# A change to a kernel

A Trainium2 kernel in raw Bass. Each change is traced through the code before it is run; then its result is given, and at the end why.

## The inputs

From the reference program:

~~~python
D_MODEL = 1024
BATCH = 1
SEQ = 512
DEPTH = 2
DEC_BATCH = 1
DEC_SEQ = 512
PAST_LEN = 128
N_MIXERS = 2
RMS_EPS = 1e-6
NEG_BIG = -1e30
A_GROUPS = ((128, 1), (512, 4), (2048, 16))
A_HEADS = 8
A_HEAD_DIM = 128
A_GROUP_WIDTH = A_HEADS * A_HEAD_DIM
A_BRANCH = A_GROUP_WIDTH
A_IN = len(A_GROUPS) * 3 * A_GROUP_WIDTH + A_BRANCH
ALIBI_MAX_EXP = 8.0
B_HEADS = 16
B_NOPE = 64
B_ROPE = 32
B_V = 64
B_Q_LORA = 384
B_KV_LORA = 256
B_BRANCH = B_HEADS * B_V
B_IN = B_Q_LORA + B_KV_LORA + B_ROPE + B_BRANCH
ROPE_THETA = 10000.0
Q_BLOCK = 128
kernel_name = "hybrid_dilated_mla_encoder"
_drawn_inputs = setup_inputs
def setup_inputs(seed: int = 0) -> dict:
    key = jax.random.key(seed)
    ks = jax.random.split(key, 13)
    n_a = (DEPTH + 1) // 2
    n_b = DEPTH // 2
    f32 = jnp.float32
    def nrm(k, shape, scale):
        return jax.random.normal(k, shape, f32) * scale
    return {
        "x_prompt": nrm(ks[0], (BATCH, SEQ, D_MODEL), 1.0),
        "x_sample": nrm(ks[1], (DEC_BATCH, DEC_SEQ, D_MODEL), 1.0),
        "norm_g": 1.0 + nrm(ks[2], (DEPTH, D_MODEL), 0.01),
        "a_w_in": nrm(ks[3], (n_a, D_MODEL, A_IN), D_MODEL ** -0.5),
        "a_w_out": nrm(ks[4], (n_a, A_BRANCH, D_MODEL), A_BRANCH ** -0.5),
        "b_w_in": nrm(ks[5], (n_b, D_MODEL, B_IN), D_MODEL ** -0.5),
        "b_q_norm_g": 1.0 + nrm(ks[6], (n_b, B_Q_LORA), 0.01),
        "b_w_q_up": nrm(ks[7], (n_b, B_Q_LORA, B_HEADS * (B_NOPE + B_ROPE)), B_Q_LORA ** -0.5),
        "b_kv_norm_g": 1.0 + nrm(ks[8], (n_b, B_KV_LORA), 0.01),
        "b_w_kv_up": nrm(ks[9], (n_b, B_KV_LORA, B_HEADS * (B_NOPE + B_V)), B_KV_LORA ** -0.5),
        "b_w_out": nrm(ks[10], (n_b, B_BRANCH, D_MODEL), B_BRANCH ** -0.5),
        "final_norm_g": 1.0 + nrm(ks[11], (D_MODEL,), 0.01),
    }
def setup_inputs(seed=0):
    import zlib
    import numpy as np
    out = dict(_drawn_inputs(seed))
    spreads = {}
    factors = {'norm_g': 8.0, 'b_q_norm_g': 8.0, 'b_kv_norm_g': 8.0, 'final_norm_g': 5.65}
    for name, (base, spread) in spreads.items():
        noise = np.random.default_rng([zlib.crc32(name.encode()), seed]).standard_normal(out[name].shape)
        drawn = base * np.exp(spread * noise) if base else spread * noise
        out[name] = __import__('jax').numpy.asarray(drawn.astype(out[name].dtype))
    for name, factor in factors.items():
        out[name] = (out[name] * factor).astype(out[name].dtype)
    return out
~~~

## The kernel

This version passes the check below. Parts that the changes do not touch are left out, as marked.

~~~python
from contextlib import ExitStack
import concourse.bass as bass
from concourse import mybir
F32 = mybir.dt.float32
F32R = mybir.dt.float32r
ALU = mybir.AluOpType
ACT = mybir.ActivationFunctionType
AX = mybir.AxisListType
P = 128
D = 1024
KT = D // P
S = 512
NB = 2
QT = S // P
NT = NB * QT
HALF = D // 2
RMS_EPS = 1e-6
A_HEADS = 8
A_DIM = 128
A_SCALE = float(A_DIM) ** -0.5
HI, LO = 0, 1
# ... lines 22 to 28 left out
LOW = {w: n for n, w in enumerate(("a11", "s2", "a12", "s3", "s1", "a22", "s4"))}
# ... lines 30 to 33 left out
QUARTER = {"a11": (0, 0), "a12": (0, 1), "a21": (1, 0), "a22": (1, 1)}
# ... lines 35 to 38 left out
KH = KT // 2
# ... lines 40 to 93 left out
def pair_steps(r, order):
# ... lines 95 to 97 left out
    own = {
# ... lines 99 to 118 left out
for k_first in range(KH):
    FIRST_PAIR += [("scale", k_first), ("turn_tokens", 1, k_first)]
    FIRST_PAIR += [("rows", "t2", k_first - 1)] if k_first else [("lo", 0, "a12")]
FIRST_PAIR += [("rows", "t2", KH - 1), ("snap", 0), ("hi", 0, "s2"), ("lo", 0, "s2"), ("hi", 0, "s3"), ("hi", 0, "s1"),
               ("hi", 0, "a22"), ("load", 1, "a11"), ("product", 0, "p2")]
FIRST_PAIR += turn_tokens(2) + [("lo", 0, "s3"), ("lo", 0, "s1")] + [("rows", "t1", j) for j in range(QT)]
FIRST_PAIR += [("load", 1, "a12"), ("hi", 1, "a11"), ("product", 0, "p6")]
FIRST_PAIR += turn_tokens(3) + [("rows", "t4", j) for j in range(QT)] + [
# ... lines 127 to 130 left out
                                ("hi", 1, "a12"), ("hi", 1, "s1"), ("hi", 1, "s2"), ("lo", 1, "a11"), ("product", 0, "p4")]
FIRST_PAIR += turn_tokens(6) + [("sum", 0, "c21"), ("take", 0, "c21"), ("hi", 1, "a22"), ("product", 0, "p3"),
                                ("sum", 0, "c12"), ("mix", 1, "s4"), ("lo", 1, "s2"), ("lo", 1, "a12"), ("take", 0, "c12")]
# ... lines 134 to 141 stand in the diff
             "p7": [("fetch", 3), ("half", 0), ("group", 0)], "p5": [("fetch", 4), ("half", 1), ("group", 1)],
             "p4": [("fetch", 5)], "p3": []}
    out = []
    for s in pair_steps(NPAIR - 1, PRODUCTS):
        if s[0] == "product" and out:
            out += after[out_p]
        if s[0] == "product":
            out_p = s[2]
        if not (s[0] in ("load", "mix", "hi", "lo") and s[1] == NPAIR):
            out += [s]
# ... lines 152 to 160 stand in the diff
TAIL += [("part", t, 2) for t in FIVE]
for t_tail in range(2 * NT):
    if t_tail > 4:
        TAIL += [("part", t_tail, u) for u in range(3)]
    TAIL += [("part", t_tail, 3), ("rest", t_tail)]
    if t_tail % 2:
# ... lines 167 to 172 stand in the diff
assert [s for s in HEAD if s in TURNERS_A] == TURNERS_A
assert [s for s in TAIL if s in TURNERS_A] == TURNERS_A[:9]
TOKEN_TURNS = 28
# ... lines 176 to 206 left out
def stage_a(nc, io, X, after, ident, minus_half, x_loaded, x_at):
    with ExitStack() as ctx:
        def sb(name, shape, dt=F32):
            return ctx.enter_context(nc.sbuf_tensor(name, shape, dt))
        def sem(name):
            return ctx.enter_context(nc.semaphore(name))
        at = {"X": x_at}
        for name, size in (("hT", 7 * 2 * KH * S * 4), ("store", 2 * (3 * NB * S + 2 * S) * 4), ("w_low", 7 * KH * P * 4)):
            at[name] = -(-nc.sbuf_base // 32) * 32
            sb(f"{name}_place", [P, size // 4])
        def over(name, at, shape, dt):
            return nc.alloc_sbuf_tensor_at(name, shape, dt, offset=at)
        hT = [over(f"hT_{o}", at["hT"] + n * 4 * KH * S * 2, [P, 2, KH * S], F32R) for n, o in enumerate(TOKENS)]
        hT_raw = [over(f"hT_raw_{o}", at["hT"] + n * 4 * KH * S * 2, [P, 2, KH * S], F32) for n, o in enumerate(TOKENS)]
        wide = 3 * NB * S
        store, store_raw = (over(f"store{n}", at["store"], [P, 2 * (wide + 2 * S)], dt)
                            for n, dt in (("", F32R), ("_raw", F32)))
        vT = sb("vT", [P, S])
        gate = sb("gate", [P, NB, S])
        bias = sb("bias", [P, 8 * P])
# ... lines 227 to 232 left out
        rstd = sb("rstd", [P, NT])
# ... lines 234 to 261 left out
        rstd_ready = sem("rstd_ready")
# ... lines 263 to 265 left out
        raw_loaded = {q: sem(f"raw_loaded_{q}") for q in QUARTER}
        bias_loaded = sem("bias_loaded")
        mixed = sem("mixed")
        w_hi = {q: sem(f"w_hi_{q}") for q in LOW}
        w_split = {q: sem(f"w_split_{q}") for q in LOW}
# ... lines 271 to 278 left out
        turned = sem("turned")
# ... lines 280 to 294 left out
        group_loaded = [sem(f"group_loaded{i}") for i in range(len(GROUPS))]
        group_hi = sem("group_hi")
        group_split = [sem(f"group_split{i}") for i in range(2)]
        own_hi = sem("own_hi")
        own_split = sem("own_split")
# ... lines 300 to 305 stand in the diff
            if w == "a22":
                return w_late[:, :]
            return w_low[:, LOW["s2" if w == "a21" else w], :]
        def rows(half, b, j):
            return X[:, b * QT + j, half * HALF:(half + 1) * HALF]
        def raw_of(h, r, w):
            if is_first(h) and r == 0 and w in ("a11", "a12"):
                return part3[:, :] if w == "a11" else part2[:, :]
            return raw(w)
        def tokens(part, o, k):
            return hT[TOKENS.index(o)][:, part, k * S:(k + 1) * S]
        def group(u, part, width=KH * S):
# ... lines 318 to 334 left out
        def _(sp):
            def load(h, r, q):
                m, half = QUARTER[q]
                if not (is_first(h) and r == 0):
                    if q == "a22":
                        sp.wait_ge(w_split["a22"], pair_no(h, r))
# ... lines 341 to 346 left out
                sp.dma_start(raw_of(h, r, q), src.rearrange("o p c -> (o p) c")).then_inc(raw_loaded[q], 16)
            def fetch(u):
# ... lines 349 to 365 left out
            def body(h, steps):
                for s in steps:
# ... lines 368 to 374 left out
                    elif s[0] == "gated":
                        b = s[1]
                        sp.wait_ge(y_ready, h * 2 - 1 + b)
                        dst = io["y_heads"][bass.ds(h - 1, 1), b].rearrange("o p c -> (o p) c")
                        sp.dma_start(dst, gate[:, b, :]).then_inc(y_stored, 16)
            load(0, 0, "a11")
            sp.dma_start(g_row, io["norm_g"][0].partition_broadcast(P)).then_inc(g_loaded, 16)
            for i in range(QT, NT):
                load_rows(sp, io, X, x_loaded, i)
# ... lines 384 to 391 left out
            body(A_HEADS, TAIL[:TAIL.index(("part", 0, 0))])
            sp.wait_ge(sum_taken, A_HEADS * SUMS_OF_HEAD)
            for i in range(QT):
                load_rows(sp, io, X, x_loaded, i)
# ... lines 396 to 401 stand in the diff
                cols = slice(b * QT, (b + 1) * QT)
                pool.wait_ge(mean_ready, b + 1)
                pool.tensor_tensor(rstd[:, cols], ms[:, cols], minus_half[:, cols], ALU.pow).then_inc(rstd_ready, 1)
            def mix(w):
                if w == "s3":
                    pool.wait_ge(raw_loaded["a11"], 16)
                    pool.wait_ge(raw_loaded["a21"], 16)
                elif w == "s1":
                    pool.wait_ge(raw_loaded["a22"], 16)
                elif w == "s4":
                    pool.wait_ge(raw_loaded["a12"], 16)
# ... lines 413 to 415 left out
                pool.tensor_tensor(raw(w), raw_of(0, 0, one), raw_of(0, 0, two), op).then_inc(mixed, 1)
            def split(h, r, w):
                pool.wait_ge(w_hi[w], pair_no(h, r) + 1)
                if w == "s1":
                    pool.wait_ge(mixed, 4 * pair_no(h, r) + 3)
                pool.tensor_tensor(weight(LO, w), raw(w), weight(HI, w), ALU.subtract).then_inc(w_split[w], 1)
            def split_group(u):
                width = group_width(u)
                pool.wait_ge(group_hi, GROUPS_SPLIT.index(u) + 1)
                pool.tensor_tensor(group(u, LO, width), group_raw(u, width), group(u, HI, width),
                                   ALU.subtract).then_inc(group_split[0], 1)
            def take(h, r, c):
# ... lines 428 to 434 left out
                pool.tensor_tensor(lo, src, hi, ALU.subtract).then_inc(qk_lo, 1)
            def body(h, steps):
                for s in steps:
                    if s[0:2] == ("rows", "t4"):
                        j = s[2]
                        pool.wait_ge(row_sum, 2 * QT)
                        pool.tensor_tensor(row_sums[:, 3, j, :], rows(1, 0, j), row_sums[:, 0, j, :],
                                           ALU.subtract).then_inc(row_diff, 1)
# ... lines 443 to 446 left out
                    elif s[0] == "gate":
                        e, g = gate_e[:, s[1], :], gate[:, s[1], :]
                        pool.wait_ge(chained, h * len(CHAIN) + CHAIN.index(f"gate{s[1]}b") + 1)
                        pool.tensor_tensor(g, g, e, ALU.mult).then_inc(gate_ready, 1)
# ... lines 451 to 458 left out
            for j in range(QT):
                pool.wait_ge(rows_scaled, 2 * QT + j + 1)
                pool.tensor_tensor(row_sums[:, 1, j, :], rows(1, 1, j), rows(0, 1, j), ALU.subtract).then_inc(row_diff, 1)
# ... lines 462 to 468 left out
            pool.tensor_tensor(after["rstd"][:, 0:QT], after["ms"][:, 0:QT], minus_half[:, 0:QT],
                               ALU.pow).then_inc(rstd_ready, 1)
            pool.wait_ge(rstd_ready, NB + 1)
        @block.scalar
        def _(act):
            def square(i):
                act.wait_ge(x_loaded[i], 16)
                act.activation(store_raw[:, i * D:(i + 1) * D], X[:, i, :], ACT.Square, accum_out=ss[:, i:i + 1]).then_inc(squared, 1)
            def turn_tokens(n, k):
                at = n * KH + k
                act.wait_ge(turned, at + 1)
                act.activation(tokens(HI, TURNED_FIRST[n], k), norm_ps[at % 4][:, :], ACT.Copy).then_inc(turn_hi, 1)
            def split(h, r, w):
                n = pair_no(h, r)
                if w in QUARTER:
                    act.wait_ge(raw_loaded[w], 16 * (n + 1))
# ... lines 485 to 490 left out
                act.activation(weight(HI, w), raw_of(h, r, w), ACT.Copy).then_inc(w_hi[w], 1)
            def snap(h, r):
                act.wait_ge(product_done, product_no(h, r, "p1") + 1)
                if r == 0 and not is_first(h):
                    act.wait_ge(turned, turn_no(h - 1, ("v_turn", 1, 0)) + 1)
# ... lines 496 to 499 left out
                act.activation(part1[:, :], x_ps[:, :], ACT.Copy).then_inc(snapped, 1)
# ... lines 501 to 505 left out
            def first_output(h, r):
                act.wait_ge(product_done, product_no(h, r, "p2") + 1)
                ps = x_ps[:, :]
                if r < 3:
# ... lines 510 to 516 left out
                    act.activation(dst, ps, ACT.Copy).then_inc(qk_hi, 1)
# ... lines 518 to 551 left out
            def weigh_probs(h, b):
                act.wait_ge(scattered, h + 1)
                for g in range(2):
                    for t in range(QT):
                        scale = wt_blk[:, b, t:t + 1] if g == 0 else wt[:, 1, b, t:t + 1]
# ... lines 557 to 564 left out
            def turn(h, s, dst):
                act.wait_ge(turned, turn_no(h, s) + 1)
                act.activation(dst, turn_ps[turn_slot(s)][:, :], ACT.Copy).then_inc(turn_hi, 1)
# ... lines 568 to 625 left out
        def _(dve):
# ... lines 627 to 630 left out
            def scale(i, cols):
                dve.scalar_tensor_tensor(X[:, i, cols], X[:, i, cols], rstd[:, i:i + 1], g_row[:, cols], ALU.mult,
                                         ALU.mult).then_inc(rows_scaled, 1)
# ... lines 634 to 716 left out
            def edge_scores(rows, slot):
                for i, t in enumerate((0, QT - 1)):
                    half = rows[:, t, i * P:(i + 1) * P].rearrange("p (s j w) -> p s j w", s=2, j=QT)
# ... lines 720 to 728 left out
            def block_scores(h, n):
# ... lines 730 to 733 left out
                rows = prob[:, 0, b]
# ... lines 735 to 756 left out
            def maxima(h, g, b):
# ... lines 758 to 760 left out
                dve.tensor_scalar(negmax[:, g, b, :], st, -A_SCALE, None, ALU.mult).then_inc(negmax_ready, 1)
# ... lines 762 to 767 left out
            def joint_softmax(h):
# ... lines 769 to 771 left out
                dve.tensor_tensor(fac[:, 1], st_dil[:, :, :, 0], joint[:], ALU.subtract).then_inc(fac_in, 1)
# ... lines 773 to 778 left out
                dve.tensor_tensor(wt[:, 1], fac[:, 1], den[:, 1], ALU.mult).then_inc(weights_ready, 1)
            def turn(h, s, dst, hi):
                dve.wait_ge(turn_hi, turn_no(h, s) + 1)
                dve.tensor_tensor(dst, turn_ps[turn_slot(s)][:, :], hi, ALU.subtract).then_inc(turn_taken, 1)
            def split_group(u):
                width = group_width(u)
                dve.wait_ge(group_hi, GROUPS_SPLIT.index(u) + 1)
                dve.tensor_tensor(group(u, LO, width), group_raw(u, width), group(u, HI, width),
                                  ALU.subtract).then_inc(group_split[1], 1)
            def body(h, steps):
                for s in steps:
                    if s[0] == "turn_tokens":
                        turn_tokens(s[1], s[2])
                    elif s[0] == "scale":
                        if s[1] == 0:
                            dve.wait_ge(rstd_ready, 2)
# ... lines 795 to 824 left out
                    elif s[0] == "turn":
                        turn(h, s, pT[LO][:, s[2] % 2, :], pT[HI][:, s[2] % 2, :])
                    elif s[0] == "gated":
# ... lines 828 to 830 left out
                        dve.tensor_tensor(gate[:, b, :], o_ps[:, :], gate[:, b, :], ALU.mult).then_inc(y_ready, 1)
                    elif s[0] == "own":
                        b = s[1]
                        dve.wait_ge(own_hi, b + 1)
                        dve.tensor_tensor(out_rows(LO, A_HEADS - 1, b), gate[:, b, :], out_rows(HI, A_HEADS - 1, b),
                                          ALU.subtract).then_inc(own_split, 1)
                    elif s[0] == "rest":
                        t = s[1]
                        i, half = divmod(t, 2)
                        cols = slice(half * HALF, (half + 1) * HALF)
                        dve.wait_ge(out_done, t + 1)
# ... lines 842 to 847 stand in the diff
                                          ALU.add).then_inc(mean_ready, 1)
            rate(0)
            dve.wait_ge(rstd_ready, 1)
            dve.wait_ge(g_loaded, 16)
            for half in range(2):
                for i in range(QT):
                    scale(i, slice(half * HALF, (half + 1) * HALF))
# ... lines 855 to 860 left out
            body(A_HEADS, TAIL)
        @block.tensor
        def _(pe):
            def turn_tokens(n, k):
# ... lines 865 to 883 left out
                ins.then_inc(turned, 1)
            def product(h, r, p):
# ... lines 886 to 888 left out
                pe.wait_ge(w_split[w], n + 1)
# ... lines 890 to 919 left out
            def turn(h, s, tiles):
                at = turn_no(h, s)
                pe.wait_ge(turn_taken, at - 1)
                for i, tile in enumerate(tiles):
                    ins = pe.transpose(turn_ps[turn_slot(s)][:, i * P:(i + 1) * P], tile, ident[:, :])
                ins.then_inc(turned, 1)
# ... lines 926 to 1006 left out
            def output(t, heads):
                i, half = divmod(t, 2)
                b, j = divmod(i, QT)
                for h in heads:
# ... lines 1011 to 1016 left out
                    if h == 0 and t >= 5:
                        pe.wait_ge(out_taken, t - 4)
# ... lines 1019 to 1022 left out
                if heads[-1] == A_HEADS - 1:
                    ins.then_inc(out_done, 1)
# ... lines 1025 to 1046 left out
            body(A_HEADS, TAIL)
B_HEADS = 16
B_PAIRS = B_HEADS // 2
B_NOPE, B_ROPE, B_V = 64, 32, 64
B_QK = B_NOPE + B_ROPE
B_SCALE = float(B_QK) ** -0.5
CQ, CKV = 384, 256
KQ, KKV = CQ // P, CKV // P
GATES = (3, 4, 5, 6, 0, 1, 2, 7)
def stage_b_in(nc, io, X, after, ident, minus_half, keep):
    cT, kT, gateT = keep["cT"], keep["kT"], keep["gateT"]
    with ExitStack() as ctx:
        def sb(name, shape, dt=F32):
            return ctx.enter_context(nc.sbuf_tensor(name, shape, dt))
        def sem(name):
            return ctx.enter_context(nc.semaphore(name))
        hT = [sb(f"hTb{s}", [P, KT, NB * S], F32R) for s in "hl"]
        w = [sb(f"wb{s}", [P, KT * (CKV + B_ROPE) + KT * P], F32R) for s in "hl"]
        scratch = gateT[:].rearrange("p m t -> p (m t)")
        scaled_x = scratch[:, 0:QT * D].rearrange("p (j d) -> p j d", j=QT)
        early, rope_parts, rope_sum = keep["rope_table"], keep["rope_parts"], keep["rope_sum"]
        rope, table = early[:, 0:2 * S].rearrange("p (a t) -> p a t", a=2), early[:, 2 * S:3 * S]
        raw = scratch[:, QT * D:QT * D + KT * CQ]
        g_col = sb("gb_col", [P, KT])
        gq_col = sb("gq_col", [P, KQ])
        gkv_col = sb("gkv_col", [P, KKV])
        rope_tab = sb("rope_tab", [P, 2, QT, B_ROPE // 2])
        key_rope = scratch[:, 7 * D:8 * D].rearrange("p (i c) -> p i c", i=NT)
        spare = raw[:, KT * (CKV + B_ROPE):]
        rot = spare[:, 0:4 * QT * B_ROPE // 2].rearrange("p (m j c) -> p m j c", m=4, j=QT)
        kr_raw = spare[:, 4 * QT * B_ROPE // 2:4 * QT * B_ROPE // 2 + NT * B_ROPE].rearrange("p (i c) -> p i c", i=NT)
        ss, ms, rstd = after["ss"], after["ms"], after["rstd"]
# ... lines 1079 to 1083 left out
        raw_loaded = sem("b_raw_loaded")
        mean_ready = sem("b_mean_ready")
        rstd_ready = sem("b_rstd_ready")
        x_scaled = sem("b_x_scaled")
        turned = sem("b_turned")
        turn_hi = sem("b_turn_hi")
        turn_taken = sem("b_turn_taken")
        w_hi = sem("b_w_hi")
        w_split = sem("b_w_split")
# ... lines 1093 to 1110 left out
        ktiles = (KQ, KKV)
        TQ, TKV = NORM_TURNS, NORM_TURNS + NB * KQ
        TR = TKV + NB * KKV
        gate_at = (KT * widths[1], 0)
        first_q = slice(KT * P, KT * P + KQ * 2 * P)
        first_kv = slice(KT * P + KQ * 2 * P, KT * P + (KQ + KKV) * 2 * P)
# ... lines 1117 to 1121 left out
        def latent(c, i):
            wide, j = (CQ, CKV)[c], i % QT
            if i < QT:
                return early[:, j * wide:(j + 1) * wide]
            at = c * QT * CQ + j * wide
            return scratch[:, at:at + wide]
# ... lines 1128 to 1134 stand in the diff
            def load_gate(n):
                sp.dma_start(gateT[:, n, :], io["b_w_gate"][n]).then_inc(graw_loaded[n], 16)
            sp.wait_ge(w_split, KT)
            sp.dma_start(raw[:, 0:KT * widths[1]], io["b_w_ckv"]).then_inc(raw_loaded, 16)
            sp.wait_ge(turned, NORM_TURNS)
            load_gate(3)
            sp.dma_start(keep["raw_kv"][:, :], io["b_w_kv"][0]).then_inc(next_loaded, 16)
            sp.dma_start(keep["raw_q"][:, :], io["b_w_q"][0]).then_inc(next_loaded, 16)
            sp.wait_ge(w_split, 2 * KT)
# ... lines 1144 to 1147 left out
            sp.wait_ge(turned, TR)
            for n in range(3):
                load_gate(n)
            sp.wait_ge(turned, TR + NB)
            load_gate(7)
            sp.dma_start(table[:, :], io["rope_dim"]).then_inc(table_loaded, 16)
            sp.wait_ge(next_loaded, 32)
        @block.gpsimd
        def _(pool):
            cols = slice(QT, 2 * QT)
            pool.wait_ge(mean_ready, 1)
            pool.tensor_tensor(rstd[:, cols], ms[:, cols], minus_half[:, cols], ALU.pow).then_inc(rstd_ready, 1)
            pool.memset(key_rope, 0.0).then_inc(zeroed, 1)
            pool.wait_ge(zeroed, 1)
            for k in range(KT):
                cols = slice(k * CQ, (k + 1) * CQ)
                pool.wait_ge(w_hi, k + 1)
                pool.tensor_tensor(w[LO][:, cols], raw[:, cols], w[HI][:, cols], ALU.subtract).then_inc(w_split, 1)
            for n in range(2 * NT):
                c, i = divmod(n, NT)
                pool.wait_ge(lat_mean, n + 1)
                pool.tensor_tensor(stat[:, 2, c, i:i + 1], stat[:, 1, c, i:i + 1], minus_half[:, 0:1],
                                   ALU.pow).then_inc(lat_rstd, 1)
            for g in range(2, KT):
                pool.wait_ge(g_hi, g + 1)
                pool.tensor_tensor(gw_all(LO, g), gateT[:, GATES[g], :], gw_all(HI, g),
                                   ALU.subtract).then_inc(g_split_next, 1)
                if g == 4:
                    for n, (raw_first, cols) in enumerate(((keep["raw_q"], first_q), (keep["raw_kv"], first_kv))):
                        pool.wait_ge(first_hi, n + 1)
                        pool.tensor_tensor(w[LO][:, cols], raw_first[:, :], w[HI][:, cols],
                                           ALU.subtract).then_inc(first_split, 1)
            part = rope[B_NOPE:B_QK]
            pool.wait_ge(rope_parts, 1)
            pool.tensor_tensor(part[:, 0], part[:, 0], part[:, 1], ALU.add).then_inc(rope_sum, 1)
            pool.wait_ge(rope_sum, 1)
# ... lines 1184 to 1190 stand in the diff
                act.wait_ge(turned, n + 1)
                if scale is None:
                    act.activation(dst, turn_ps[n % 4][:, :], ACT.Copy).then_inc(turn_hi, 1)
                else:
                    act.activation(dst, turn_ps[n % 4][:, :], ACT.Copy, scale=scale).then_inc(turn_hi, 1)
            def norm_turn(b, k):
                turn(b * KT + k, hT[HI][:, k, b * S:(b + 1) * S], g_col[:, k:k + 1])
            def square(c, i):
                n = c * NT + i
                act.wait_ge(lat_done, n + 1)
                cols = (CQ, CKV)[c]
                act.activation(latent(c, i), proj_ps[n % 4][:, 0:cols], ACT.Square,
                               accum_out=stat[:, 0, c, i:i + 1]).then_inc(lat_squared, 1)
            def latent_turn(c, b, k):
                turn((TQ, TKV)[c] + b * ktiles[c] + k, cT[c][HI][:, k, b * S:(b + 1) * S],
                     (gq_col, gkv_col)[c][:, k:k + 1])
            def split_gate(g):
# ... lines 1208 to 1212 left out
                act.activation(gw_all(HI, g), gateT[:, GATES[g], :], ACT.Copy).then_inc(g_hi, 1)
# ... lines 1214 to 1242 left out
            for b in range(NB):
                n = TR + b
                act.wait_ge(turned, n + 1)
                for par in range(2):
                    ins = act.activation(kT[HI][B_NOPE:B_QK, par, b, :], turn_ps[n % 4][B_NOPE:B_QK, :], ACT.Copy)
                ins.then_inc(turn_hi, 1)
            for n in range(KT):
                for b in range(NB):
                    act.wait_ge(gate_done, 2 * n + b + 1)
                    act.activation(gateT[:, GATES[n], b * S:(b + 1) * S], proj_ps[(2 * n + b) % 4][:, :], ACT.Exp,
                                   scale=-1.0).then_inc(gate_exp, 1)
                if n + 2 < KT:
                    split_gate(n + 2)
                if n == 2:
                    act.wait_ge(next_loaded, 32)
                    act.activation(w[HI][:, first_q], keep["raw_q"][:, :], ACT.Copy).then_inc(first_hi, 1)
                    act.activation(w[HI][:, first_kv], keep["raw_kv"][:, :], ACT.Copy).then_inc(first_hi, 1)
        @block.vector
        def _(dve):
            def rate(b):
                cols = slice(b * QT, (b + 1) * QT)
# ... lines 1264 to 1271 stand in the diff
                ins.then_inc(x_scaled, 1)
            def split_w(c, k):
                cols = slice(k * widths[c], (k + 1) * widths[c])
                dve.wait_ge(w_hi, c * KT + k + 1)
                dve.tensor_tensor(w[LO][:, cols], raw[:, cols], w[HI][:, cols], ALU.subtract).then_inc(w_split, 1)
            def turn(n, hi, lo, scale):
                dve.wait_ge(turn_hi, n + 1)
                dve.scalar_tensor_tensor(lo, turn_ps[n % 4][:, :], scale, hi, ALU.mult,
                                         ALU.subtract).then_inc(turn_taken, 1)
            def norm_turn(b, k):
                cols = slice(b * S, (b + 1) * S)
                turn(b * KT + k, hT[HI][:, k, cols], hT[LO][:, k, cols], g_col[:, k:k + 1])
            def normalize(c, i):
                n, cols = c * NT + i, (CQ, CKV)[c]
                dve.wait_ge(lat_squared, n + 1)
                dve.tensor_scalar(stat[:, 1, c, i:i + 1], stat[:, 0, c, i:i + 1], 1.0 / cols, RMS_EPS,
                                  ALU.mult, ALU.add).then_inc(lat_mean, 1)
# ... lines 1289 to 1291 left out
                dve.tensor_scalar(latent(c, i), proj_ps[n % 4][:, 0:cols], stat[:, 2, c, i:i + 1],
                                  None, ALU.mult).then_inc(lat_taken, 1)
            def latent_turn(c, b, k):
                tok = slice(b * S, (b + 1) * S)
                turn((TQ, TKV)[c] + b * ktiles[c] + k, cT[c][HI][:, k, tok], cT[c][LO][:, k, tok],
                     (gq_col, gkv_col)[c][:, k:k + 1])
            def split_gate(g):
# ... lines 1299 to 1306 stand in the diff
            dve.wait_ge(rstd_ready, 1)
            scale(1, 0)
            scale(1, 1)
            normalize(0, 0)
# ... lines 1311 to 1318 left out
            dve.wait_ge(w_split, KT)
# ... lines 1320 to 1322 left out
            for k in range(KQ):
# ... lines 1324 to 1331 left out
            half = B_ROPE // 2
            for b in range(NB):
# ... lines 1334 to 1344 left out
                dve.tensor_tensor(dst[:, :, B_NOPE + half:B_QK], rot[:, 2], rot[:, 3], ALU.add).then_inc(rope_done, 1)
# ... lines 1346 to 1357 left out
            for n in range(KT):
                for b in range(NB):
# ... lines 1360 to 1366 left out
                    dve.tensor_tensor(g, proj_ps[m % 4][:, :], g, ALU.mult).then_inc(gate_taken, 1)
            dve.wait_ge(table_loaded, 16)
            dve.wait_ge(ring_done, 1)
            dve.tensor_tensor(rope[B_NOPE:B_QK, 0, :], turn_ps[0][B_NOPE:B_QK, :], table[B_NOPE:B_QK, :], ALU.mult)
            dve.tensor_tensor(rope[B_NOPE:B_QK, 1, :], turn_ps[0][B_QK:P, :], table[B_QK:P, :],
                              ALU.mult).then_inc(rope_parts, 1)
        @block.tensor
        def _(pe):
            def turn(n, tiles):
                if n >= 4:
                    pe.wait_ge(turn_taken, n - 3)
                for j, tile in enumerate(tiles):
# ... lines 1379 to 1385 stand in the diff
                n = c * NT + i
                if n >= 4:
                    pe.wait_ge(lat_taken, n - 3)
                for k in range(KT):
                    if c == 0 and i % QT == 0:
                        pe.wait_ge(turn_taken, i // QT * KT + k + 1)
                    pe.wait_ge(w_split, c * KT + k + 1)
# ... lines 1393 to 1542 left out
        before = len(range(slot, len(first), banks)) - len(each) // banks + n // banks
# ... lines 1544 to 1547 left out
def stage_b_heads(nc, io, X, ident, minus_half, keep):
    cT, kT, gateT = keep["cT"], keep["kT"], keep["gateT"]
    with ExitStack() as ctx:
        def sb(name, shape, dt=F32):
            return ctx.enter_context(nc.sbuf_tensor(name, shape, dt))
        def sem(name):
            return ctx.enter_context(nc.semaphore(name))
        qT = [sb(f"qT{s}", [P, 2, NB, S], F32R) for s in "hl"]
# ... lines 1556 to 1558 left out
        pT = [sb(f"pTb{s}", [P, 2, S], F32R) for s in "hl"]
        o_low = sb("o_low", [P, S])
        y = sb("yb", [P, NB, S])
        yT = [sb(f"yTb{s}", [P, NB, S], F32R) for s in "hl"]
# ... lines 1563 to 1566 left out
        wq = [sb(f"wq{s}", [P, KQ * 2 * P], F32R) for s in "hl"]
        wkv = [sb(f"wkv{s}", [P, KKV * 2 * P], F32R) for s in "hl"]
        wo = [sb(f"wo{s}", [P, D], F32R) for s in "hl"]
# ... lines 1570 to 1572 left out
        ss, ms, rstd = sb("ssf", [P, NT]), sb("msf", [P, NT]), sb("rstdf", [P, NT])
# ... lines 1574 to 1586 left out
        turned, turn_hi, turn_taken = sem("turnedb"), sem("turnb_hi"), sem("turnb_taken")
# ... lines 1588 to 1590 left out
        rstd_ready, row_ready, stored = sem("f_rstd_ready"), sem("f_row_ready"), sem("f_stored")
# ... lines 1592 to 1604 left out
        def _(sp):
# ... lines 1606 to 1609 left out
            def body(p, steps):
                for s in steps:
# ... lines 1612 to 1616 left out
                    if s[0] == "split_out":
                        half = s[1]
# ... lines 1619 to 1633 left out
        def _(pool):
# ... lines 1635 to 1638 left out
            def body(p, steps):
                first = isinstance(p, int) and p == 0
                for s in steps:
# ... lines 1642 to 1655 left out
                    elif s[0] == "rope":
                        hd, b = s[1:]
                        n = unit(p, 2 * hd + b)
                        rows = slice(B_NOPE, B_QK)
# ... lines 1660 to 1673 left out
                    elif s[0] == "fold" and not by_vector(p, s[1]):
                        n = unit(p, s[1])
                        hd, b = UNITS[s[1] % 4]
                        rows = slice(hd * B_V, (hd + 1) * B_V)
# ... lines 1678 to 1682 left out
                    elif s[0] == "y" and not by_vector(p, s[1]):
                        n = unit(p, s[1])
                        hd, b = UNITS[s[1] % 4]
                        rows = slice(hd * B_V, (hd + 1) * B_V)
# ... lines 1687 to 1698 left out
        def _(act):
# ... lines 1700 to 1703 left out
            def body(p, steps):
                for s in steps:
# ... lines 1706 to 1728 left out
                    elif s[0] == "q_up":
                        hd, b = s[1:]
                        act.wait_ge(ring_done, n + 1)
                        act.activation(qT[HI][0:B_NOPE, hd, b, :], ps[0:B_NOPE, :], ACT.Copy,
                                       scale=B_SCALE).then_inc(q_hi, 1)
# ... lines 1734 to 1765 left out
                    elif s[0] == "fold":
                        N = unit(p, s[1])
                        hd, b = UNITS[s[1] % 4]
                        rows = slice(hd * B_V, (hd + 1) * B_V)
                        act.wait_ge(o_done, N + 1)
                        act.activation(o_low[0:B_V, :], o_ps[B_V:2 * B_V, :], ACT.Copy).then_inc(o_copied, 1)
                    elif s[0] == "y":
                        N = unit(p, s[1])
                        hd, b = UNITS[s[1] % 4]
                        rows = slice(hd * B_V, (hd + 1) * B_V)
# ... lines 1776 to 1790 left out
        def _(dve):
            def body(p, steps):
                for s in steps:
# ... lines 1794 to 1845 left out
                    elif s[0] == "fold":
                        N = unit(p, s[1])
                        hd, b = UNITS[s[1] % 4]
                        rows = slice(hd * B_V, (hd + 1) * B_V)
# ... lines 1850 to 1857 left out
                    elif s[0] == "y" and by_vector(p, s[1]):
                        N = unit(p, s[1])
                        hd, b = UNITS[s[1] % 4]
                        rows = slice(hd * B_V, (hd + 1) * B_V)
# ... lines 1862 to 1866 left out
                    elif s[0] in ("out", "own"):
                        half, i = divmod(s[1], NT)
# ... lines 1869 to 1885 left out
        def _(pe):
# ... lines 1887 to 1890 left out
            def body(p, steps):
                first = isinstance(p, int) and p == 0
                for s in steps:
# ... lines 1894 to 1943 left out
                    elif s[0] == "turn":
# ... lines 1945 to 1953 left out
                        ins.then_inc(turned, 1)
                    elif s[0] == "v_turn":
# ... lines 1956 to 1963 left out
                        ins.then_inc(turned, 1)
# ... lines 1965 to 1976 left out
                    elif s[0] in ("out", "own"):
                        half, i = divmod(s[1], NT)
# ... lines 1979 to 1982 left out
                        if i == 0:
                            pe.wait_ge(o_w_split, 2 * at - 1 + half)
# ... lines 1985 to 1989 left out
def load_rows(sp, io, X, x_loaded, i):
    b, j = divmod(i, QT)
    src = io[("x_prompt", "x_sample")[b]][0].rearrange("(u j) d -> u j d", j=QT)
    sp.dma_start(X[:, i, :], src[:, j, :]).then_inc(x_loaded[i], 16)
# ... lines 1994 to 2007 left out
def build(nc, io):
    with ExitStack() as ctx:
        x_at = -(-nc.sbuf_base // 32) * 32
        X = ctx.enter_context(nc.sbuf_tensor("X", [P, NT, D], F32))
        ident = ctx.enter_context(nc.sbuf_tensor("ident", [P, P], F32))
        minus_half = ctx.enter_context(nc.sbuf_tensor("minus_half", [P, NT], F32))
        after = {n: ctx.enter_context(nc.sbuf_tensor(f"row_{n}", [P, NT], F32)) for n in ("ss", "ms", "rstd")}
        x_loaded = [ctx.enter_context(nc.semaphore(f"x_loaded{i}")) for i in range(NT)]
        io["y_heads"] = nc.dram_tensor("y_heads", (A_HEADS, NB, P, S), F32, kind="Internal").ap()
        constants(nc, io, X, ident, minus_half, x_loaded)
        stage_a(nc, io, X, after, ident, minus_half, x_loaded, x_at)
        with ExitStack() as inner:
# ... lines 2020 to 2028 stand in the diff
                "rope_sum": inner.enter_context(nc.semaphore("rope_sum")),
                "rope_table": sb("rope_table", [P, 3 * S], F32),
                "raw_kv": sb("raw_kv", [P, KKV * 2 * P], F32),
                "raw_q": sb("raw_q", [P, KQ * 2 * P], F32),
            }
            stage_b_in(nc, io, X, after, ident, minus_half, keep)
            stage_b_heads(nc, io, X, ident, minus_half, keep)
def _alibi():
    import numpy as np
    slopes = (2.0 ** (-8.0 * np.arange(1, 25) / 24)).astype(np.float32).reshape(3, A_HEADS).astype(np.float64)
    grid = np.arange(S).reshape(P, QT).T.reshape(-1)
# ... lines 2040 to 2070 left out
def kernel(**inputs):
# ... lines 2072 to 2107 left out
    io = {n: nc.dram_tensor(n, a.shape, F32, kind="ExternalInput").ap() for n, a in arrays.items()}
    for n in ("y_prompt", "y_sample"):
        io[n] = nc.dram_tensor(n, (1, S, D), F32, kind="ExternalOutput").ap()
# ... lines 2111 to 2113 left out
~~~

## The check

Each version is built for the chip and then run in the instruction-level simulator with its race detector on. The run must end, and the outputs must be finite and agree with the reference within bounds. A version can fail by a data race, a semaphore race, a deadlock, NaN or inf, wrong values, a read of memory that it has not written, or a refusal by the build. The simulator fills memory that was never written with NaN and refuses most reads of bytes that still belong to an earlier tile. The race detector takes semaphore waits and drains, with what follows from them, as order. Queue order serves between TensorE's matmuls and transposes, except in the row-tile case below; on another engine it does not order a compute instruction's write after an earlier compute instruction's read, whatever the distance. It also counts as data races, when nothing orders them, two engines on one PSUM bank and 32-partition quadrant, reads included; two matmuls from different row tiles of one tiling mode into one bank and quadrant; and two Pool instructions in which different Q7 cores both read or both write the same 16 partitions, the cores being counted from each operand's start partition. A wait on an engine's compute instruction covers its earlier compute instructions. Most reads of SBUF or PSUM bytes last written under another tensor's name are refused, padding included.

## Change 1, to the kernel above

~~~diff
--- before.py
+++ after.py
@@ -134,8 +134,8 @@
 HEAD = [s for r in range(NPAIR) for s in pair_steps(r, PRODUCTS)]
 FIRST_HEAD = FIRST_PAIR + [s for r in range(1, NPAIR) for s in pair_steps(r, PRODUCTS)
                              if s[0] not in ("late", "turn", "weigh", "gated")]
-GROUPS = (("w", 0), ("y", 0, 0), ("w", 1), ("y", 0, 1), ("w", 2), ("w", 3), ("y", 1, 0), ("y", 1, 1))
-GROUPS_SPLIT = (0, 1, 2, 3, 4, 5, 7, 6)
+GROUPS = (("w", 0), ("y", 0, 0), ("y", 0, 1), ("w", 1), ("w", 2), ("w", 3), ("y", 1, 0), ("y", 1, 1))
+GROUPS_SPLIT = (0, 1, 3, 2, 4, 5, 7, 6)
 GROUPS_BY = ((1, 3, 5, 7, 6), (0, 2, 4))
 def last_pair():
     after = {"p1": [("fetch", 0)], "p6": [("fetch", 1)], "p2": [("fetch", 2), ("fetch", 7)],
@@ -152,9 +152,9 @@
     return out + after["p3"]
 LAST_HEAD = [s for r in range(NPAIR - 1) for s in pair_steps(r, PRODUCTS) if s != ("bias",)] + last_pair()
 FIVE = range(5)
-TAIL = [("late",), ("turn", 0, 0), ("fetch", 6), ("part", 0, 0), ("weigh", 0, 0), ("turn", 0, 1), ("half", 2),
-        ("part", 1, 0), ("weigh", 0, 1), ("turn", 0, 2), ("group", 2), ("part", 2, 0), ("weigh", 0, 2), ("turn", 0, 3),
-        ("half", 3), ("part", 3, 0), ("weigh", 0, 3), ("gated", 0), ("turn", 1, 0), ("own", 0), ("group", 3), ("part", 4, 0),
+TAIL = [("late",), ("turn", 0, 0), ("fetch", 6), ("part", 0, 0), ("weigh", 0, 0), ("turn", 0, 1), ("half", 3),
+        ("part", 1, 0), ("weigh", 0, 1), ("turn", 0, 2), ("group", 3), ("part", 2, 0), ("weigh", 0, 2), ("turn", 0, 3),
+        ("half", 2), ("part", 3, 0), ("weigh", 0, 3), ("gated", 0), ("turn", 1, 0), ("own", 0), ("group", 2), ("part", 4, 0),
         ("weigh", 1, 0), ("turn", 1, 1), ("half", 4), ("part", 0, 1), ("weigh", 1, 1), ("turn", 1, 2), ("group", 4),
         ("part", 1, 1), ("weigh", 1, 2), ("turn", 1, 3), ("half", 5), ("part", 2, 1), ("weigh", 1, 3), ("gated", 1),
         ("own", 1), ("group", 5), ("part", 3, 1), ("part", 4, 1), ("half", 7), ("group", 7), ("half", 6), ("group", 6)]
@@ -167,6 +167,8 @@
         TAIL += [("square", t_tail // 2)]
     if t_tail == 9:
         TAIL += [("rate",)]
+    if 11 <= t_tail:
+        TAIL += [("scaled", t_tail - 11)] * (t_tail < 15)
 TURNERS_A = [("late",), ("turn", 0, 0), ("turn", 0, 1), ("turn", 0, 2), ("turn", 0, 3), ("turn", 1, 0), ("turn", 1, 1),
              ("turn", 1, 2), ("turn", 1, 3), ("v_turn", 2, 0), ("v_turn", 2, 1), ("v_turn", 0, 0), ("v_turn", 1, 1),
              ("v_turn", 1, 0)]
@@ -300,6 +302,7 @@
         out_done = sem("out_done")
         out_taken = sem("out_taken")
         row_squared = sem("row_squared")
+        cq_loaded = sem("cq_loaded")
         def weight(part, w):
             return low[:, LOW[w], :] if part == LO else w_high[:, HIGH[w], :]
         def raw(w):
@@ -396,6 +399,9 @@
             sp.wait_ge(turned, turn_no(A_HEADS, ("turn", 1, 3)) + 1)
             for i in range(QT, NT):
                 load_rows(sp, io, X, x_loaded, i)
+            sp.wait_ge(out_done, NT)
+            sp.dma_start(hT_raw[2][:].rearrange("p a c -> p (a c)")[:, 0:KT * CQ], io["b_w_cq"]).then_inc(cq_loaded, 16)
+            sp.wait_ge(cq_loaded, 16)
         @block.gpsimd
         def _(pool):
             def rate(b):
@@ -842,6 +848,13 @@
                         dve.wait_ge(x_loaded[i], 32)
                         dve.tensor_tensor(X[:, i, cols], out_ps[t % 5][:, :], X[:, i, cols],
                                           ALU.add).then_inc(out_taken, 1)
+                    elif s[0] == "scaled":
+                        j = s[1]
+                        if j == 0:
+                            dve.wait_ge(rstd_ready, NB + 1)
+                            dve.wait_ge(out_taken, NT)
+                        dst = hT_raw[1][:].rearrange("p a c -> p (a c)")[:, j * D:(j + 1) * D]
+                        dve.tensor_scalar(dst, X[:, j, :], after["rstd"][:, j:j + 1], None, ALU.mult)
                     elif s[0] == "rate":
                         dve.wait_ge(row_squared, QT)
                         dve.tensor_scalar(after["ms"][:, 0:QT], after["ss"][:, 0:QT], 1.0 / D, RMS_EPS, ALU.mult,
@@ -1128,7 +1141,6 @@
         block = ctx.enter_context(nc.Block())
         @block.sync
         def _(sp):
-            sp.dma_start(raw[:, :], io["b_w_cq"]).then_inc(raw_loaded, 16)
             for dst, name in ((g_col, "g1"), (gq_col, "gq"), (gkv_col, "gkv")):
                 sp.dma_start(dst[:, :], io[name]).then_inc(small_loaded, 16)
             sp.dma_start(rope_tab[:].rearrange("p a j c -> p (a j c)"), io["rope_tok"]).then_inc(small_loaded, 16)
@@ -1184,7 +1196,8 @@
         @block.scalar
         def _(act):
             def split_w(c, k):
-                act.wait_ge(raw_loaded, 16 * (c + 1))
+                if c:
+                    act.wait_ge(raw_loaded, 16)
                 cols = slice(k * widths[c], (k + 1) * widths[c])
                 act.activation(w[HI][:, cols], raw[:, cols], ACT.Copy).then_inc(w_hi, 1)
             def turn(n, dst, scale=None):
@@ -1264,8 +1277,7 @@
                 dve.tensor_scalar(ms[:, cols], ss[:, cols], 1.0 / D, RMS_EPS, ALU.mult, ALU.add).then_inc(mean_ready, 1)
             def scale(b, c):
                 cols = slice(c * HALF, (c + 1) * HALF)
-                if b:
-                    dve.wait_ge(turned, (c + 1) * KT // 2)
+                dve.wait_ge(turned, (c + 1) * KT // 2)
                 for j in range(QT):
                     i = b * QT + j
                     ins = dve.tensor_scalar(scaled_x[:, j, cols], X[:, i, cols], rstd[:, i:i + 1], None, ALU.mult)
@@ -1299,8 +1311,6 @@
                 dve.wait_ge(g_hi, g + 1)
                 dve.tensor_tensor(gw_all(LO, g), gateT[:, GATES[g], :], gw_all(HI, g), ALU.subtract).then_inc(g_split, 1)
             rate(1)
-            scale(0, 0)
-            scale(0, 1)
             dve.wait_ge(small_loaded, 64)
             for k in range(KT):
                 norm_turn(0, k)
@@ -1379,7 +1389,8 @@
                     ins = pe.transpose(turn_ps[n % 4][:, j * P:(j + 1) * P], tile, ident[:, :])
                 ins.then_inc(turned, 1)
             def norm_turns(b, c):
-                pe.wait_ge(x_scaled, 2 * b + c + 1)
+                if b:
+                    pe.wait_ge(x_scaled, c + 1)
                 for k in range(c * KT // 2, (c + 1) * KT // 2):
                     turn(b * KT + k, [scaled_x[:, j, k * P:(k + 1) * P] for j in range(QT)])
             def latent_rows(c, i):
@@ -2020,9 +2031,9 @@
             def sb(name, shape, dt):
                 return inner.enter_context(nc.sbuf_tensor(name, shape, dt))
             keep = {
-                "cT": [[sb(f"c{n}T{s}", [P, kt, NB * S], F32R) for s in "hl"] for n, kt in (("q", KQ), ("kv", KKV))],
                 "kT": [sb(f"kT{s}", [P, 2, NB, S], F32R) for s in "hl"],
                 "gateT": sb("gateT", [P, B_PAIRS, NB * S], F32),
+                "cT": [[sb(f"c{n}T{s}", [P, kt, NB * S], F32R) for s in "hl"] for n, kt in (("q", KQ), ("kv", KKV))],
                 "bank": [inner.enter_context(nc.psum_tensor(f"bankB{i}", [P, S], F32)) for i in range(8)],
                 "ring_done": inner.enter_context(nc.semaphore("ring_done")),
                 "rope_parts": inner.enter_context(nc.semaphore("rope_parts")),
~~~

### Trace

1. The hunks in order.
- GROUPS and GROUPS_SPLIT: group 2 becomes ("y", 0, 1) and group 3 becomes ("w", 1).
- TAIL: `half`/`group` 3 now come before 2.
- New ("scaled", 0..3) steps after t_tail 11 to 14.
- New semaphore cq_loaded. SP loads `b_w_cq` into hT_raw[2] during stage A.
- DVE writes X times rstd into hT_raw[1].
- Stage B drops its own `b_w_cq` load. The ACT `split_w` wait changes.
- `scale(0, 0)` and `scale(0, 1)` are removed. The `turned` wait becomes unconditional, and the PE x_scaled wait is dropped for b = 0.
- `cT` is allocated after `gateT`.

2. Group order. GROUPS_SPLIT = (0, 1, 3, 2, 4, 5, 7, 6). The new TAIL issues half/group 2 steps as 3, then 2, then 4, 5, 7, 6, after 0 and 1 from `last_pair`. Does `pool.wait_ge(group_hi, GROUPS_SPLIT.index(u) + 1)` follow that? Group 3 waits for 3 and group 2 waits for 4, matching issue order. GROUPS_BY gives one engine 1, 3, 5, 7, 6 and the other 0, 2, 4; each keeps its relative order. The slot mapping and PE waits inside `output` are left out, so only the printed counts close.

3. Stage A's `scaled`, trips j = 0, 1, 3. The range is t_tail 11 to 14, giving j = 0 to 3. At j = 0 DVE waits rstd_ready at NB + 1 = 3, which Pool raises after writing `after["rstd"][:, 0:QT]`, and out_taken at 8, which DVE raises with the X writes of t = 0..7, covering X rows 0..3. `dst` is columns j*1024 to (j+1)*1024 of a [128, 4096] view; the last ends at 4096, so it is in bounds. Operands are fp32 in SBUF with a [P, 1] scalar, legal for VectorE. Does the `rate` step come first? It stands after t_tail 9, whose `row_squared` wait is for the four squares issued through t_tail 7, so no cycle shows.

4. Could PE still read hT[1] then? The groups with u = 1 and 2 are now both halves of y for b = 0, used by outputs t = 0..7 if slot u holds group u; the mapping line is left out. DVE's out_taken 8 follows its own wait for out_done 8, which PE raises at the end of t = 7. The Trainium skill's TensorE page states that matmuls complete in program order, so outputs 0..7 are finished. SP's `sp.wait_ge(out_done, NT)` is likewise 8 before it overwrites hT_raw[2]. Under that mapping, which the regrouping fits, nothing races.

5. The new DMA. KT*CQ = 8*384 = 3072 columns of 4096, 12288 bytes per partition, and io["b_w_cq"] previously filled raw[:, :] of the same width. SP waits cq_loaded at 16, the full increment, so the data has landed before SP leaves the stage. CQ is a module constant defined by call time.

6. Do the bytes line up with stage B? X is 32768 bytes, ident 512, minus_half 32, the three row tensors 96: 33408 past x_at, a multiple of 32. Call it H; hT_place begins there if `sbuf_base` carries no other padding. Each hT tile is 2*2048*4 = 16384 bytes. hT_raw[1] is H+16384..H+32768 and hT_raw[2] starts at H+32768. After stage A's stack closes, kT takes 2 tensors of 2*2*512*4 = 8192 bytes each, H..H+16384. Then gateT takes 8*1024*4 = 32768 bytes from H+16384. `scaled_x` is scratch[:, 0:4096], H+16384..H+32768, the bytes of hT_raw[1]. `raw` begins at column 4096, H+32768, the bytes of hT_raw[2]. The addresses coincide, which is why `cT` was moved.

7. Who writes those bytes under the name the reader uses? `scratch = gateT[:].rearrange(...)`, so `scaled_x` and `raw` are both views of tensor gateT. With `scale(0, 0)`, `scale(0, 1)` and the `raw[:, :]` DMA removed, no printed line in stage B writes gateT columns 0..4095 before PE's `norm_turns(0, c)` reads them; `scale(1, 0)` waits for turned >= 4, so it comes after. The last writes went through hT_raw[1], allocated by `alloc_sbuf_tensor_at` under a name of the form `hT_raw_{o}`. The check says that most reads of bytes last written under another tensor's name are refused. The PE transpose of `scaled_x[:, j, k*P:(k+1)*P]` is a read of bytes last written under another tensor's name, already at b = 0, k = 0, j = 0.

8. The same holds for `raw`. ACT's `split_w(0, 0)` reads raw[:, 0:384] with no wait for c = 0, and the last writer was the DMA into hT_raw[2]. Does stage A itself pair views the same way and read across names? The printed aliases do not: `split_group` reads `group_raw` for loaded data and `group(u, HI)` for the rounded copy, and `tokens` is named hT for ACT's write. The split into hT and hT_raw, with separate readers for each, gives no example of a read across names.

9. Remaining stage B counts. raw_loaded is now raised first by the ckv load, so c = 1 waiting for 16 is right on the printed lines; lines 1144 to 1147 are left out. SP issues that load after `w_split` reaches KT, so the first split has finished with raw. x_scaled is now 1 and 2 for b = 1, and PE waits c + 1. `scale(1, c)` waits turned 4 and 8, i.e. until PE has read the matching half of b = 0's rows. These close, and no cycle appears.

10. Space: `cT`, `kT` and `gateT` are permuted and nothing grows in SBUF; one semaphore is added.

11. Forecast. The counts, bounds and stage A waits close as far as printed. The certain fault is the handoff: gateT is read by ACT with its bytes last written as an hT_raw tensor of stage A. It is met at the first weight split of stage B on every schedule. A race over an unseen group slot is only possible. The expected failure is a refused read of bytes holding another tensor's data.

Verdict before the run: it reads memory that it has not written, or goes out of bounds (chance of passing: 13 in 100).

### Result

The version read memory that it had not written, or went out of bounds.

~~~text
RuntimeError: Attempt to read data for sbuf tensor gateT (id: 56) accessed memory that's potentially conflicting with
  - hT_raw_b21_87 (line 220, 
~~~

## Trying a fix

Steps 7 and 8 found it: the message's `gateT` is the reader, and `hT_raw_b21_87` (line 220, then cut) is a stage A `hT_raw` view. Both `scaled_x` and `raw` can take the handles that wrote them, since stage B's own accesses can use those too.

~~~diff
--- before.py
+++ after.py
@@ -1059,4 +1059,5 @@
             body(A_HEADS - 1, LAST_HEAD)
             body(A_HEADS, TAIL)
+    return hT_raw
 B_HEADS = 16
 B_PAIRS = B_HEADS // 2
@@ -1067,5 +1068,5 @@
 KQ, KKV = CQ // P, CKV // P
 GATES = (3, 4, 5, 6, 0, 1, 2, 7)
-def stage_b_in(nc, io, X, after, ident, minus_half, keep):
+def stage_b_in(nc, io, X, after, ident, minus_half, keep, handed):
     cT, kT, gateT = keep["cT"], keep["kT"], keep["gateT"]
     with ExitStack() as ctx:
@@ -1077,8 +1078,8 @@
         w = [sb(f"wb{s}", [P, KT * (CKV + B_ROPE) + KT * P], F32R) for s in "hl"]
         scratch = gateT[:].rearrange("p m t -> p (m t)")
-        scaled_x = scratch[:, 0:QT * D].rearrange("p (j d) -> p j d", j=QT)
+        scaled_x = handed[1][:].rearrange("p a c -> p (a c)")[:, 0:QT * D].rearrange("p (j d) -> p j d", j=QT)
         early, rope_parts, rope_sum = keep["rope_table"], keep["rope_parts"], keep["rope_sum"]
         rope, table = early[:, 0:2 * S].rearrange("p (a t) -> p a t", a=2), early[:, 2 * S:3 * S]
-        raw = scratch[:, QT * D:QT * D + KT * CQ]
+        raw = handed[2][:].rearrange("p a c -> p (a c)")[:, 0:KT * CQ]
         g_col = sb("gb_col", [P, KT])
         gq_col = sb("gq_col", [P, KQ])
@@ -2027,5 +2028,5 @@
         io["y_heads"] = nc.dram_tensor("y_heads", (A_HEADS, NB, P, S), F32, kind="Internal").ap()
         constants(nc, io, X, ident, minus_half, x_loaded)
-        stage_a(nc, io, X, after, ident, minus_half, x_loaded, x_at)
+        handed = stage_a(nc, io, X, after, ident, minus_half, x_loaded, x_at)
         with ExitStack() as inner:
             def sb(name, shape, dt):
@@ -2043,5 +2044,5 @@
                 "raw_q": sb("raw_q", [P, KQ * 2 * P], F32),
             }
-            stage_b_in(nc, io, X, after, ident, minus_half, keep)
+            stage_b_in(nc, io, X, after, ident, minus_half, keep, handed)
             stage_b_heads(nc, io, X, ident, minus_half, keep)
 def _alibi():
~~~

The first transposes and weight splits now read through the handles that stage A wrote, and stage B's later `scaled_x` and `raw` writes use the same handles. Latents with i >= QT, `key_rope` and gates keep `gateT` and are written before they are read. Addresses, counts and space stay as they were. The risks are a left-out line that reads these bytes through `scratch`, and a stage A group slot race that the refusal hid. Chance of passing: 80 in 100.

The patched version passed the check.

The run confirms that reading the handed bytes through stage A's own handles, with `raw` and `scaled_x` kept there throughout, satisfies the check; the patched version was not run on a chip. By the arithmetic of step 6 the addresses are as before, and the data and waits are unchanged, so the patch only quiets the check and gives up nothing of the change. The five hunks were tested together, so the run does not prove the `scaled_x` line or the `raw` line alone.

## Why change 1 failed

The deciding rule is the stated check, confirmed by the message: most reads of bytes last written under another tensor's name are refused. Before the change, `scale(0, 0)`, `scale(0, 1)` and the load into `raw` wrote those bytes as `gateT` before any read. By the code's address arithmetic a chip would read the intended values, so only the checker objects; not run.

The trace in hindsight. Steps 6 to 8 decided it: the byte layout, and the absence of a stage B write under the reader's name before the first reads. Their numbers hold when recounted.

The result settles that the tensors overlap, which step 6 left conditional on padding. Steps 2, 4 and 9 rest on left-out lines for the slot mapping and SP's later loads. The patched version leaves the new group order and those loads as they were and passes, so under the check those doubts close.

To carry over. When a change hands data from one stage to the next by matching addresses, compare the tensor name of the last write with the name used by each first read, since removing the old in-stage writes leaves the bytes under the earlier name.
